# A change to a kernel

A Trainium2 kernel in raw Bass. Each change is traced through the code before it is run; then its result is given, and at the end why.

## The inputs

From the reference program:

~~~python
D_MODEL = 1024
BATCH = 1
SEQ = 512
DEPTH = 2
GRID_W = 64
CTX_LEN = 256
N_MIXERS = 2
N_A_LAYERS = (DEPTH + 1) // 2
N_B_LAYERS = DEPTH // 2
CHUNK = 64
EPS = 1e-6
N_MOD = 6
A_HEADS = 8
A_DK = D_MODEL // 16
A_DV = D_MODEL // 8
A_PROJ = 2 * A_HEADS * A_DK + 2 * A_HEADS * A_DV + 4 * A_HEADS
CONV_W = 5
B_HEADS = 8
B_DK = D_MODEL // B_HEADS
B_DV = D_MODEL // B_HEADS
B_PROJ = 2 * B_HEADS * B_DK + 2 * B_HEADS * B_DV
ROPE_BASE = 10000.0
N_EXPERTS = 16
EXPERT_FF = D_MODEL
CAPACITY_FACTOR = 2
DEPTH_2 = 1
MIX_WIDTH = D_MODEL
DA_HEADS = 4
DA_QK_DIM = 64
DA_V_DIM = 2 * DA_QK_DIM
DA_WIDTH = DA_HEADS * DA_V_DIM
GLA_HEADS = 4
GLA_V_DIM = 64
GLA_K_DIM = GLA_V_DIM // 2
GLA_WIDTH = GLA_HEADS * GLA_V_DIM
GLA_GATE_RANK = 16
GLA_GATE_NORM = 16.0
GLA_CHUNK = 64
POOL_WINDOWS = (2, 4, 8, 16)
POOL_GROUPS = 4
POOL_WIDTH = MIX_WIDTH - DA_WIDTH - GLA_WIDTH
POOL_GROUP_DIM = POOL_WIDTH // POOL_GROUPS
DA_Q_COLS = DA_HEADS * 2 * DA_QK_DIM
DA_V_COLS = DA_WIDTH
def setup_inputs(seed=0):
    out = dict(first_inputs(seed))
    for name, value in second_inputs(seed + 1).items():
        if name != "x":
            out[name + "_2"] = value
    return out
def setup_inputs(seed=0):
    import zlib
    import numpy as np
    out = dict(_drawn_inputs(seed))
    spreads = {}
    factors = {'norm_mix_g': 4.553,
     'norm_ffn_g': 4.888,
     'mlstm_conv_b': 8.0,
     'mlstm_igate_b': 8.0,
     'mlstm_head_norm_g': 5.833,
     'ret_group_norm_g': 8.0,
     'lambda_vecs_2': 5.166,
     'gla_gate_b_2': 5.596}
    for name, (base, spread) in spreads.items():
        noise = np.random.default_rng([zlib.crc32(name.encode()), seed]).standard_normal(out[name].shape)
        drawn = base * np.exp(spread * noise) if base else spread * noise
        out[name] = jnp.asarray(drawn.astype(out[name].dtype))
    for name, factor in factors.items():
        out[name] = (out[name] * factor).astype(out[name].dtype)
    return out
~~~

## The kernel

This version passes the check below. Parts that the changes do not touch are left out, as marked.

~~~python
from contextlib import ExitStack
import numpy as np
import concourse.bass as bass
from concourse import mybir
F32 = mybir.dt.float32
U32 = mybir.dt.uint32
ACT = mybir.ActivationFunctionType
ALU = mybir.AluOpType
AX_X = mybir.AxisListType.X
P = 128
D = 1024
KT = D // P
# ... lines 13 to 15 left out
TT = LT + CT
# ... lines 17 to 20 left out
A_DK, DV = 64, 128
CONV_W = 5
EXPERTS = 16
# ... lines 24 to 63 left out
class Steps:
    def __init__(self, eng, sem, at=0):
        self.eng, self.sem, self.at = eng, sem, at
    def __call__(self, ins):
        self.at += 1
        ins.then_inc(self.sem, 1)
# ... lines 70 to 80 left out
        self.ident = sb("ident", [P, P])
# ... lines 82 to 87 left out
def square_sums(ctx, nc, K, name, parts, ready, sq=None):
# ... lines 89 to 105 left out
class Feed:
# ... lines 107 to 110 left out
        self.sig = Signals(nc, name)
        self.landed = [self.sig[f"landed_{s}"] for s in range(4)]
# ... lines 113 to 118 left out
    def prefetch(self, sp, ahead=1):
        if self.at + ahead < len(self.layers):
            w = self.layers[self.at + ahead][0]
            pair = 2 * ((self.at + ahead) % 2)
            for s in range(2):
                sp.dma_start(self.slot(s, ahead), w[s]).then_inc(self.landed[pair + s], 16)
    def wait(self, pe, s, i):
        slot = 2 * (self.at % 2) + s
        pe.wait_ge(self.landed[slot], i * 16 + (self.count[slot] + 1) * 16)
    def load(self, sp, c, s):
        w = self.layers[self.at][0]
        sp.dma_start(self.slot(s), w[c]).then_inc(self.landed[2 * (self.at % 2) + s], 16)
# ... lines 131 to 133 left out
    def done(self):
        chunks = self.layers[self.at][0].shape[0]
# ... lines 136 to 140 left out
class Modulations:
    def __init__(self, nc, ctx, K, dram, sig, name, parts):
        sb = lambda n, s: ctx.enter_context(nc.sbuf_tensor(f"{name}_{n}", s, F32))
        pb = lambda n, s: ctx.enter_context(nc.psum_tensor(f"{name}_{n}", s, F32))
        self.K, self.dram, self.sig, self.parts = K, dram, sig, parts
# ... lines 146 to 148 left out
    def load(self, eng, first=0, end=None):
        for n in range(first, len(self.parts) if end is None else end):
            layer, part = self.parts[n]
            if n >= 1:
                eng.wait_ge(self.sig["ada_product"], n)
            eng.dma_start(self.w[:], self.dram["ada_w"][layer, part]).then_inc(self.sig["ada_landed"], 16)
    def products(self, pe, n):
        sig = self.sig
        pe.wait_ge(sig["ada_landed"], 16 * (n + 1))
        if n >= 1:
            pe.wait_ge(sig["ada_mod"], n)
        for k in range(KT):
            for c in range(4):
                mm = pe.matmul(self.ps[32 * c:32 * c + 32, 0:D // 4], self.K.cond[:, k], self.w[:, k, c * 256:(c + 1) * 256],
                               start=(k == 0), stop=(k == KT - 1))
        mm.then_inc(sig["ada_product"], 1)
        pe.wait_ge(sig["ada_row"], n + 1)
        for b in range(2):
            mm = pe.transpose(self.ps_t[:, b * P:(b + 1) * P], self.row[:, b * P:(b + 1) * P], self.K.ident[:])
        mm.then_inc(sig["ada_turned"], 1)
    def evacuate(self, dve, n):
        sig, K = self.sig, self.K
        layer, part = self.parts[n]
# ... lines 172 to 177 left out
        for r in range(2):
            out = K.mod[:, layer, r, part * KT:(part + 1) * KT, 0].rearrange("p (c b) -> p c b", b=2)
            ins = dve.tensor_tensor(out, turned[:, :, :, r], bias, ALU.add)
        if part in (1, 4):
            ins.then_inc(sig["ada_scale"], 1)
            dve.wait_ge(sig["ada_scale"], sum(p in (1, 4) for _, p in self.parts[:n + 1]))
            g = VEC_AT["norm_mix_g" if part == 1 else "norm_ffn_g"] + layer * KT
            for r in range(2):
                ins = dve.scalar_tensor_tensor(K.gain[:, layer, part // 3, r, :, 0],
                                               K.mod[:, layer, r, part * KT:(part + 1) * KT, 0], 1.0,
                                               K.vec[:, g:g + KT, 0], ALU.add, ALU.mult)
        ins.then_inc(sig["ada_mod"], 1)
def first_stage(nc, K, dram, prefetch):
    sig = Signals(nc, "first")
    with ExitStack() as ctx:
# ... lines 193 to 195 left out
        with nc.Block() as block:
            @block.sync
            def _(sp):
                sp.dma_start(K.vec[:, :, 0], dram["vec"]).then_inc(sig["vec"], 16)
                sp.dma_start(K.ident[:], dram["ident"]).then_inc(sig["ident"], 16)
# ... lines 201 to 205 left out
            def _(act):
                act.wait_ge(sig["vec"], 16)
                act.wait_ge(sig["cleared"], 1)
                for r, who in enumerate(("c", "c_ctx")):
                    ins = act.activation(K.cond[:, :, r], K.cols(who, KT), ACT.Silu)
                ins.then_inc(sig["cond"], 1)
# ... lines 212 to 217 left out
            def _(pe):
                pe.wait_ge(sig["cond"], 1)
                pe.wait_ge(sig["ident"], 16)
                mods.products(pe, 0)
                mods.products(pe, 1)
# ... lines 223 to 229 left out
def dense(nc, K, dram, name, feed, rhs, segments, evacuate, by_token=0, setup=None, engine="vector", mods=(),
          beside=None):
    w, kt, cols = feed.layers[feed.at]
    chunks = w.shape[0]
    per_chunk = by_token or cols // P
    per_round = 2 * per_chunk
    rounds = chunks // 2
    sig = Signals(nc, name)
# ... lines 238 to 243 left out
    with ExitStack() as ctx:
        ps = ctx.enter_context(nc.psum_tensor(f"{name}_ps", [P, 2, 1024], F32))
        side = Modulations(nc, ctx, K, dram, sig, name, mods) if mods else None
        tile_done, psum_free = sig["tile_done"], sig["psum_free"]
        with nc.Block() as block:
            @block.sync
            def _(sp):
                other(sp, "sync", 0)
                if rounds > 1:
                    with sp.Fori(1, rounds) as i:
# ... lines 254 to 256 left out
                if chunks % 2:
                    sp.wait_ge(tile_done, (rounds - 1) * per_round + per_chunk)
                    feed.load(sp, chunks - 1, 0)
# ... lines 260 to 267 left out
            def _(pe):
                def products(i, s):
                    feed.wait(pe, s, i)
                    ring = feed.slot(s)
                    for m in range(per_chunk):
                        t = s * per_chunk + m
                        pe.wait_ge(psum_free, i * per_round + t + 1)
                        if by_token:
                            for k in range(kt):
                                mm = pe.matmul(ps[:, t % 2, 0:cols], rhs[:, k, m * P:(m + 1) * P], ring[:, k],
                                               start=(k == 0), stop=(k == kt - 1))
                        else:
                            for a, b in segments:
                                for k in range(kt):
                                    mm = pe.matmul(ps[:, t % 2, a:b], ring[:, k, m * P:(m + 1) * P],
                                                   rhs[:, k, a:b], start=(k == 0), stop=(k == kt - 1))
                        mm.then_inc(tile_done, 1)
                other(pe, "tensor", 0)
                for n, (c0, c1) in enumerate(zip(cuts, cuts[1:])):
                    with pe.Fori(c0, c1) as i:
                        for s in range(2):
                            products(i, s)
                    if mods:
                        side.products(pe, n)
                if chunks % 2:
                    products(rounds, 0)
                other(pe, "tensor", 1)
            def evacuation(eng):
                if setup:
                    setup(eng, sig)
                eng.sem_inc(psum_free, 2)
# ... lines 299 to 305 left out
                for n, (c0, c1) in enumerate(zip(cuts, cuts[1:])):
                    with eng.Fori(c0, c1) as i:
# ... lines 308 to 311 left out
                if chunks % 2:
# ... lines 313 to 331 left out
def norm_stage(nc, K, name, out, segments, gain, shift, prefetch=None, again=False):
    T = segments[-1][1]
    sig = Signals(nc, name)
    with ExitStack() as ctx:
        rstd = ctx.enter_context(nc.sbuf_tensor(f"{name}_rstd", [P, TOK], F32))
        ps = ctx.enter_context(nc.psum_tensor(f"{name}_ps", [P, 1024], F32))
# ... lines 338 to 340 left out
        with nc.Block() as block:
# ... lines 342 to 349 left out
            def _(act):
                act.wait_ge(sig["summed"], 1)
                act.activation(rstd[:, 0:T], ps[:, 0:T], ACT.Sqrt, bias=K.col("eps"), scale=1.0 / D).then_inc(sig["root"], 1)
                if shift:
                    for k in range(KT):
                        act.wait_ge(sig["scaled"], k + 1)
                        for r, (a, b) in enumerate(segments):
# ... lines 357 to 365 left out
            def _(dve):
# ... lines 367 to 369 left out
                for k in range(KT):
                    for r, (a, b) in enumerate(segments):
                        ins = dve.scalar_tensor_tensor(out[:, k, a:b], K.x[:, k, a:b], gain(r, k), rstd[:, a:b],
                                                       ALU.mult, ALU.mult)
                    ins.then_inc(sig["scaled"], 1)
    sig.release()
def modulated_norm(nc, K, name, layer, part, segments, prefetch=None):
    norm_stage(nc, K, name, K.h, segments,
               lambda r, k: K.gain[:, layer, part, r, k, :],
               lambda r, k: K.mod[:, layer, r, 3 * part * KT + k, :], prefetch)
# ... lines 380 to 383 left out
def add_gated(K, segments, layer, part):
    def evacuate(dve, sig, n, ps, done):
        for r, (a, b) in enumerate(segments):
            ins = dve.scalar_tensor_tensor(K.x[:, n, a:b], ps[:, a:b], K.mod[:, layer, r, (3 * part + 2) * KT + n, :],
                                           K.x[:, n, a:b], ALU.mult, ALU.add)
            if b == segments[-1][1]:
                ins.then_inc(done, 1)
    return evacuate
def log_sigmoid_on_vector(dve, steps, sig, key, z, y, s, t, out, scale=1.0):
    steps(dve.scalar_tensor_tensor(y, z, -1.0, z, ALU.mult, ALU.max))
    dve.sem_inc(sig[key + "_abs"], 1)
# ... lines 395 to 408 left out
def route(nc, K, dram, layer, nt, streams, router, router_landed, ids):
    name = f"route{layer}"
    T = nt * P
    sig = Signals(nc, name)
    with ExitStack() as ctx:
        sb = lambda n, s, t=F32: ctx.enter_context(nc.sbuf_tensor(f"{name}_{n}", s, t))
        logits_t = sb("logits_t", [EXPERTS, T])
        aff = sb("aff", [P, nt, EXPERTS])
        top, total = sb("top", [P, nt]), sb("total", [P, nt])
        work = sb("work", [EXPERTS, T])
        best = sb("best", [EXPERTS, 96])
        found = sb("found", [EXPERTS, 96], U32)
        place = sb("place", [EXPERTS, 96])
        lists = sb("lists", [EXPERTS, 5, P])
        h_tok = sb("h_tok", [P, nt, D])
        zero = sb("zero", [P, D])
        pb = lambda n, s: ctx.enter_context(nc.psum_tensor(f"{name}_{n}", s, F32))
        ps_t = pb("pst", [P, 4, 512])
        ps_l = pb("psl", [P, 512])
        ps_a = pb("psa", [P, 1024])
        by_tok = ps_l[:, 0:nt * EXPERTS].rearrange("p (t e) -> p t e", e=EXPERTS)
        turned = ps_l[:, 0:5 * EXPERTS].rearrange("p (n e) -> p n e", e=EXPERTS)
        h_rows, acc_lat, acc_ctx = (dram[n + str(layer)] for n in ("h_rows", "acc_lat", "acc_ctx"))
        acc = [acc_lat.rearrange("(t p a) c -> p t (a c)", p=P, a=2), acc_ctx.rearrange("(t p a) c -> p t (a c)", p=P, a=4)]
        with nc.Block() as block:
            @block.sync
            def _(sp):
                sp.wait_ge(sig["zero"], 1)
                stores = 0
                for r, (t0, t1, _, _) in enumerate(streams):
# ... lines 439 to 447 left out
            def _(pe):
                pe.wait_ge(router_landed, 16)
                for k in range(KT):
                    for g in range(nt // 2):
                        mm = pe.matmul(ps_a[32 * g:32 * g + EXPERTS, 0:2 * P], router[:, k], K.h[:, k, 2 * g * P:2 * (g + 1) * P],
                                       start=(k == 0), stop=(k == KT - 1))
                mm.then_inc(sig["logits"], 1)
                def turn_h(u):
                    if u >= 4:
                        pe.wait_ge(sig["h_copied"], u - 3)
                    for q in range(4):
                        k = (u % 2) * 4 + q
                        mm = pe.transpose(ps_t[:, u % 4, q * P:(q + 1) * P],
                                          K.h[:, k, (u // 2) * P:(u // 2 + 1) * P], K.ident[:])
# ... lines 462 to 465 left out
                for tt in range(nt):
                    mm = pe.transpose(by_tok[:, tt], logits_t[:, tt * P:(tt + 1) * P], K.ident[0:EXPERTS, 0:EXPERTS])
# ... lines 468 to 471 left out
                for tt in range(nt):
                    mm = pe.transpose(ps_a[0:EXPERTS, tt * P:(tt + 1) * P], aff[:, tt], K.ident[:])
                mm.then_inc(sig["aff_turned"], 1)
                pe.wait_ge(sig["lists"], 1)
                for n in range(5):
                    mm = pe.transpose(turned[:, n], lists[:, n], K.ident[0:EXPERTS, 0:EXPERTS])
                mm.then_inc(sig["turned"], 1)
            @block.scalar
            def _(act):
                for u in range(2 * nt):
                    act.wait_ge(sig["h_turned"], u + 1)
                    act.activation(h_tok[:, u // 2, (u % 2) * 512:(u % 2 + 1) * 512], ps_t[:, u % 4],
                                   ACT.Copy).then_inc(sig["h_copied"], 1)
# ... lines 485 to 488 left out
            def _(dve):
                step = Steps(dve, sig["dve"])
                dve.wait_ge(sig["logits"], 1)
                for g in range(nt // 2):
                    ins = dve.tensor_copy(logits_t[:, 2 * g * P:2 * (g + 1) * P], ps_a[32 * g:32 * g + EXPERTS, 0:2 * P])
                ins.then_inc(sig["logits_out"], 1)
# ... lines 495 to 497 left out
                dve.tensor_tensor(aff[:], by_tok, top[:].unsqueeze(2).to_broadcast([P, nt, EXPERTS]),
# ... lines 499 to 502 left out
                dve.tensor_tensor(aff[:], aff[:], total[:].unsqueeze(2).to_broadcast([P, nt, EXPERTS]),
                                  ALU.mult).then_inc(sig["aff"], 1)
                step(dve.memset(lists[:], 0.0))
                dve.wait_ge(sig["aff_turned"], 1)
                step(dve.tensor_copy(work[:], ps_a[0:EXPERTS, 0:T]))
                for t0, t1, s0, s1 in streams:
                    row = work[:, t0 * P:t1 * P]
                    for s in range(s0, s1, 8):
                        step(dve.max(best[:, s:s + 8], row))
                        step(dve.max_index(found[:, s:s + 8], best[:, s:s + 8], row))
                        if s + 8 < s1:
                            step(dve.match_replace(row, best[:, s:s + 8], row, -1.0))
                for r, (t0, t1, s0, s1) in enumerate(streams):
                    n, parts = s1 - s0, P // (s1 - s0)
                    step(dve.tensor_copy(place[:, s0:s1], found[:, s0:s1]))
                    step(dve.tensor_scalar(lists[:, 0, s0:s1], place[:, s0:s1], float(t0 * P), None, ALU.add))
                    for q in range(parts):
                        step(dve.tensor_scalar(lists[:, 1 + r, q * n:(q + 1) * n], place[:, s0:s1], float(parts), float(q),
                                               ALU.mult, ALU.add))
                        step(dve.tensor_copy(lists[:, 3 + r, q * n:(q + 1) * n], best[:, s0:s1]))
                dve.sem_inc(sig["lists"], 1)
                dve.wait_ge(sig["turned"], 1)
                dve.tensor_copy(ids["rows"][:], turned[:, 0:3])
                dve.tensor_copy(ids["gates"][:, :, :, 0], turned[:, 3:5])
    sig.release()
def experts_stage(nc, K, dram, layer, segments):
    nt = LT if len(segments) == 1 else TT
    both = nt == TT
    ns = CAP_LAT + (CAP_CTX if both else 0)
    name = f"moe{layer}"
# ... lines 533 to 538 stand in the diff
        gates = sb("gates", [P, 2, EXPERTS, 1])
        SLOTS = 12
        ring = sb("ring", [P, SLOTS, 2, D])
# ... lines 542 to 551 stand in the diff
            sbs = lambda n, s: sub.enter_context(nc.sbuf_tensor(f"{name}_{n}", s, F32))
            rows = sbs("rows", [P, D])
            xs = sbs("xs", [P, 2, KT, P])
            silu_l, silu_c = sbs("silu_l", [P, HALF]), sbs("silu_c", [P, QUARTER])
            hid_l, hid_c = sbs("hid_l", [P, HALF]), sbs("hid_c", [P, QUARTER])
# ... lines 557 to 673 stand in the diff
            acc_tok = sub.enter_context(nc.sbuf_tensor(f"{name}_acc", [P, nt, D], F32))
            ps = sub.enter_context(nc.psum_tensor(f"{name}_acc_ps", [P, 8, 512], F32))
            units = [(r, dt) for r in range(len(streams)) for dt in range(KT)]
            squares, sums = square_sums(sub, nc, K, f"{name}_sum", [(dt, streams[r][0] * P, streams[r][1] * P) for r, dt in units],
                                        lambda eng, sig, u: eng.wait_ge(sig["summed"], u + 1))
            with nc.Block() as block:
                block.scalar(lambda act: squares(act, sig))
                block.gpsimd(lambda pool: sums(pool, sig))
                @block.sync
                def _(sp):
                    sp.dma_start(acc_tok[:, 0:LT], acc_lat.rearrange("(t p a) c -> p t (a c)", p=P, a=2)).then_inc(sig["lat"], 16)
                    if both:
                        sp.dma_start(acc_tok[:, LT:TT], acc_ctx.rearrange("(t p a) c -> p t (a c)", p=P, a=4)).then_inc(sig["ctx"], 16)
                @block.tensor
                def _(pe):
                    for u, (r, dt) in enumerate(units):
                        t0, t1, _, _ = streams[r]
                        pe.wait_ge(sig[("lat", "ctx")[r]], 16)
                        if u >= 8:
                            pe.wait_ge(sig["summed"], u - 7)
                        for tt in range(t0, t1):
                            mm = pe.transpose(ps[:, u % 8, (tt - t0) * P:(tt - t0 + 1) * P], acc_tok[:, tt, dt * P:(dt + 1) * P],
                                              K.ident[:])
                        mm.then_inc(sig["turned"], 1)
                @block.vector
                def _(dve):
                    for u, (r, dt) in enumerate(units):
                        t0, t1, _, _ = streams[r]
                        dve.wait_ge(sig["turned"], u + 1)
                        xv = K.x[:, dt, t0 * P:t1 * P]
                        dve.scalar_tensor_tensor(xv, ps[:, u % 8, 0:(t1 - t0) * P], K.mod[:, layer, r, 5 * KT + dt, :], xv,
# ... lines 705 to 711 left out
def runs(tiles):
    out = []
    for t in tiles:
        if out and out[-1][1] == t:
            out[-1] = (out[-1][0], t + 1)
        else:
            out.append((t, t + 1))
# ... lines 719 to 730 left out
def mlstm_gates(nc, ctx, K, dram, gate_rows, gate_tok, v):
# ... lines 732 to 735 left out
    ps = ctx.enter_context(nc.psum_tensor("gates_ps", [P, 1024], F32))
# ... lines 737 to 748 left out
    def turn(pe, sig):
        pe.wait_ge(sig["m_exp"], 1)
        for u, kind in enumerate((0, 2)):
            for tt in range(TT):
                mm = pe.transpose(turned[:, u * TT + tt], gate_rows[:, kind, tt * P:(tt + 1) * P], K.ident[0:R, 0:R])
# ... lines 754 to 759 left out
    def chain(dve, sig):
# ... lines 761 to 765 left out
        for kind, (t, bias) in enumerate(((ig, "ig_b"), (fg, "fg_b"))):
            for d in range(2):
                rows = slice(32 * d, 32 * d + HEADS)
                at = 32 * (2 * kind + d)
                for seg, (a, b) in enumerate(BOTH):
# ... lines 771 to 777 left out
        for d in range(2):
            rows = slice(32 * d, 32 * d + HEADS)
            for seg, (a, b) in enumerate(BOTH):
# ... lines 781 to 783 left out
        dve.sem_inc(sig["rows"], 1)
# ... lines 785 to 790 left out
def mlstm_attention(nc, K, dram, qk, v, gate_rows, gate_tok, y):
    sig = Signals(nc, "mlstm")
    with ExitStack() as ctx:
# ... lines 794 to 799 left out
        part = sb("part", [P, 3, DV])
        ps_s = ctx.enter_context(nc.psum_tensor("mlstm_pss", [P, 2, 1024], F32))
        ps_o = ctx.enter_context(nc.psum_tensor("mlstm_pso", [P, 2, 2, 512], F32))
        out = lambda d, half: ps_o[:, d, half, 0:3 * (DV + 1)].rearrange("p (t c) -> p t c", t=3)
# ... lines 804 to 806 left out
        with nc.Block() as block:
# ... lines 808 to 849 left out
            def _(act):
                for h in range(HEADS):
# ... lines 852 to 854 left out
                    for j in range(TT):
                        for d in range(2):
# ... lines 857 to 860 left out
                            ins = act.activation(blocks(h, d, j, j, j + 1), diag[:, h % 2, 2 * j + d], ACT.Exp)
                        ins.then_inc(sig["exp"], 1)
            @block.vector
            def _(dve):
                dve.wait_ge(sig["mask"], 16)
                count = Steps(dve, sig["dve"])
                def normalise(h, half):
                    for d in range(2):
                        dve.wait_ge(sig["mixed"], 2 * TT * h + 6 * (half + 1))
                        em = gate_tok[:, TT + 3 * half:TT + 3 * half + 3, 32 * d + h]
                        count(dve.scalar_tensor_tensor(den[:, d], out(d, half)[:, :, DV], -1.0, em, ALU.mult, ALU.max))
                        count(dve.tensor_tensor(den[:, d], out(d, half)[:, :, DV], den[:, d], ALU.max))
                        count(dve.reciprocal(den[:, d], den[:, d]))
                        by = den[:, d].unsqueeze(2).to_broadcast([P, 3, DV])
                        yv = y[:, 3 * half:3 * half + 3, h * DV:(h + 1) * DV]
                        if d == 0:
                            count(dve.tensor_tensor(yv, out(d, half)[:, :, 0:DV], by, ALU.mult))
                        else:
                            count(dve.tensor_tensor(part[:], out(d, half)[:, :, 0:DV], by, ALU.mult))
                            count(dve.tensor_tensor(yv, yv, part[:], ALU.add))
                        dve.sem_inc(sig["normalised"], 1)
# ... lines 882 to 891 left out
                for h in range(HEADS):
                    if h + 1 < HEADS:
                        form_diagonals(h + 1)
                    for j in range(TT):
                        dve.wait_ge(sig["scores"], TT * h + j + 1)
                        dve.wait_ge(sig["exp"], TT * h + j + 1)
                        for d in range(2):
                            for i0, i1 in runs(tiles_seen(d, j)):
                                bl = blocks(h, d, j, i0, i1)
                                ins = dve.scalar_tensor_tensor(bl, ps_s[:, j % 2, i0 * P:i1 * P], A_DK ** -0.5, bl,
                                                               ALU.mult, ALU.mult)
                        ins.then_inc(sig["weighted"], 1)
# ... lines 904 to 911 left out
def mlstm_finish(nc, K, y, o, out, prefetch):
    sig = Signals(nc, "mfin")
    with ExitStack() as ctx:
# ... lines 915 to 917 left out
        ps = ctx.enter_context(nc.psum_tensor("mfin_ps", [P, 2, 1024], F32))
        with nc.Block() as block:
# ... lines 920 to 946 left out
            def _(pe):
                pe.wait_ge(sig["scaled"], TT)
                for h in range(HEADS):
                    if h >= 2:
                        pe.wait_ge(sig["gated"], h - 1)
                    for tt in range(TT):
                        mm = pe.transpose(ps[:, h % 2, tt * P:(tt + 1) * P], y[:, tt, h * DV:(h + 1) * DV], K.ident[:])
# ... lines 954 to 971 left out
def mlstm_projections(nc, K, dram, qk, v, o, gate_rows, gate_tok):
    with ExitStack() as ctx:
# ... lines 974 to 981 left out
        def evacuate(dve, sig, n, ps, done):
# ... lines 983 to 988 left out
            dve.sem_inc(done, 1)
# ... lines 990 to 1001 left out
        def silu(act, sig):
            for n in range(KT):
                act.wait_ge(sig["conv"], n * 7 + 8)
                act.activation(qk[:, n], qk[:, n], ACT.Silu, bias=K.col("conv_b", n))
# ... lines 1006 to 1012 left out
        with ExitStack() as sub:
            gates = mlstm_gates(nc, sub, K, dram, gate_rows, gate_tok, v)
# ... lines 1015 to 1018 left out
    S, R = sq.shape[1], rstd.shape[1]
# ... lines 1020 to 1047 left out
def column_norm(nc, K, name, units, ones, count):
    sig = Signals(nc, name)
    with ExitStack() as ctx:
        sq = ctx.enter_context(nc.sbuf_tensor(f"{name}_sq", [P, 2, LAT], F32))
        rstd = ctx.enter_context(nc.sbuf_tensor(f"{name}_rstd", [P, 2, LAT], F32))
        ps = ctx.enter_context(nc.psum_tensor(f"{name}_ps", [P, 2, 512], F32))
# ... lines 1054 to 1059 left out
def rotate_and_centre(nc, ctx, dram, q, k, v):
# ... lines 1061 to 1071 left out
    def turn(dve, sig):
# ... lines 1073 to 1081 left out
        for u, x in enumerate(units):
# ... lines 1083 to 1086 left out
            dve.sem_inc(sig["rotated"], 1)
    return {"gpsimd": (load, None), "vector": (turn, None)}
def retention_layer(nc, K, dram):
    SCALE = DV ** -0.5
    NL, NC = 7 * P, 5 * P
    with ExitStack() as ctx:
# ... lines 1093 to 1109 left out
        def evacuate_g(act, sig, n, ps, done):
            act.activation(g[:, n], ps[:, 0:LAT], ACT.Silu).then_inc(done, 1)
# ... lines 1112 to 1114 left out
        sig = Signals(nc, "ret")
        with ExitStack() as sub:
            sbs = lambda n, s: sub.enter_context(nc.sbuf_tensor(f"reta_{n}", s, F32))
# ... lines 1118 to 1127 left out
            ps_s = sub.enter_context(nc.psum_tensor("ret_pss", [P, 4, 512], F32))
            ps_y = sub.enter_context(nc.psum_tensor("ret_psy", [P, 2, 512], F32))
            ps_n = sub.enter_context(nc.psum_tensor("ret_psn", [P, 512], F32))
            with nc.Block() as block:
# ... lines 1132 to 1165 left out
                def _(act):
# ... lines 1167 to 1179 left out
                    for h in range(HEADS):
                        if h >= 1:
                            act.wait_ge(sig["weighted"], TT * h)
                        act.activation(lat_w[:], later, ACT.Copy, scale=logg[:, h:h + 1]).then_inc(sig["lat_later"], 1)
# ... lines 1184 to 1196 left out
                def _(dve):
                    step = Steps(dve, sig["dve"])
                    log_sigmoid_on_vector(dve, step, sig, "g", K.cols("decay_logit", 16), la[:], lb[:], lc[:], logg[:])
                    dve.sem_inc(sig["logg"], 1)
                    dve.wait_ge(sig["tables"], 80)
                    def gate(h):
                        dve.wait_ge(sig["squared"], h + 1)
                        step(dve.scalar_tensor_tensor(y[:, h], ps_y[:, h % 2], K.col("ret_gn_g", h), g[:, h], ALU.mult,
                                                      ALU.mult))
                        dve.sem_inc(sig["copied"], 1)
                    def normalise(h):
# ... lines 1208 to 1210 left out
                        dve.sem_inc(sig["normed"], 1)
                    for h in range(HEADS):
# ... lines 1213 to 1215 left out
                        dve.sem_inc(sig["lat_log"], 1)
# ... lines 1217 to 1239 left out
def hybrid_attention(nc, K, dram, f, v, out):
    sig = Signals(nc, "da")
    H = DA_HEADS
    NB = 5 * P
    with ExitStack() as ctx:
# ... lines 1245 to 1253 left out
        ps_s = ctx.enter_context(nc.psum_tensor("da_pss", [P, 2, 512], F32))
# ... lines 1255 to 1259 left out
        with nc.Block() as block:
# ... lines 1261 to 1313 left out
            def copy_turned(act, u):
# ... lines 1315 to 1318 left out
                act.activation(wt[:, u % 2, 0:i + 1].rearrange("p j c -> p (j c)"), ps_t[:, u % 2, 0:(i + 1) * P],
                               ACT.Copy).then_inc(sig["turned_out"], 1)
# ... lines 1321 to 1334 left out
            def _(dve):
# ... lines 1336 to 1339 left out
                dve.sem_inc(sig["lam_sums"], 1)
# ... lines 1341 to 1351 left out
                for u, (h, i) in enumerate(units):
                    for m in range(2):
# ... lines 1354 to 1364 left out
                        dve.sem_inc(sig["top"], 1)
# ... lines 1366 to 1378 left out
def hybrid_preparation(nc, ctx, K, dram, f, H, pooled):
    sb = lambda n, s: ctx.enter_context(nc.sbuf_tensor(f"hprep_{n}", s, F32))
    pb = lambda n, s: ctx.enter_context(nc.psum_tensor(f"hprep_{n}", s, F32))
# ... lines 1382 to 1398 left out
    def products(pe, sig):
        pe.wait_ge(sig["tables"], 96)
        for k in range(KT):
            mm = pe.matmul(ps_z[0:GLA_RANK, 0], w_lr[:, k], K.h[:, k, 0:LAT], start=(k == 0), stop=(k == KT - 1))
        mm.then_inc(sig["rank"], 1)
        pe.wait_ge(sig["rank_out"], 1)
        pe.matmul(ps_z[:, 1], gate_w[:], lr[:], start=True, stop=True).then_inc(sig["z"], 1)
        norm["tensor"](pe, sig)
# ... lines 1407 to 1434 left out
    def pool_means(pool, sig):
# ... lines 1436 to 1457 left out
        pool.sem_inc(sig["pooled"], 1)
    return {"sync": (load, None), "tensor": (products, pool_product), "scalar": (roots, None),
            "vector": (decays, pool_scale), "gpsimd": (pool_means, None)}
def gated_linear_attention(nc, K, dram, f, v, out, H, heads_out):
    sig = Signals(nc, "gla")
# ... lines 1463 to 1465 left out
    with ExitStack() as ctx:
# ... lines 1467 to 1475 left out
        ps_a = ctx.enter_context(nc.psum_tensor("gla_psa", [P, GLA_HEADS, 512], F32))
        ps_u = ctx.enter_context(nc.psum_tensor("gla_psu", [P, 2, 512], F32))
# ... lines 1478 to 1480 left out
        with nc.Block() as block:
# ... lines 1482 to 1516 left out
            def _(act):
# ... lines 1518 to 1522 left out
                act.activation(k_tok[:].rearrange("p t c -> p (t c)"), ps_u[:, 0], ACT.Copy).then_inc(sig["k_tok"], 1)
                norm["scalar"](act, sig)
            @block.vector
            def _(dve):
# ... lines 1527 to 1531 left out
                dve.sem_inc(sig["decayed"], 1)
                step(dve.memset(state[:, 0], 0.0))
                for n in range(N):
                    dve.wait_ge(sig["outer"], n + 1)
                    dve.tensor_tensor(grown[:, n], ps_u[:, n % 2, 0:W], heads[:], ALU.mult).then_inc(sig["grown"], 1)
# ... lines 1537 to 1540 left out
                dve.sem_inc(sig["states"], 1)
# ... lines 1542 to 1550 left out
def hybrid_block(nc, K, dram, out):
    def add(dve, sig, n, ps, done):
        dve.tensor_tensor(K.x[:, n, 0:LAT], ps[:, 0:LAT], K.x[:, n, 0:LAT], ALU.add).then_inc(done, 1)
    with ExitStack() as ctx:
# ... lines 1555 to 1564 left out
        def evacuate_v(act, c, tt, ps, done):
            act.activation(v[:, tt, bass.ds(c * CHUNK_COLS, CHUNK_COLS)], ps, ACT.Copy).then_inc(done, 1)
# ... lines 1567 to 1576 left out
    with ExitStack() as ctx:
# ... lines 1578 to 1581 left out
        def evacuate_gate(act, sig, n, ps, done):
            act.activation(ff[:, n], ps[:, 0:LAT], ACT.Silu).then_inc(done, 1)
# ... lines 1584 to 1596 left out
        K = Kept(nc, ctx)
# ... lines 1598 to 1676 left out
    for layer in range(DEPTH):
# ... lines 1678 to 1700 left out
def kernel(**inputs):
# ... lines 1702 to 1705 left out
    dram = {n: nc.dram_tensor(f"in_{n}", v.shape, F32, kind="ExternalInput").ap() for n, v in arrays.items()}
    for layer in range(DEPTH):
        for n, shape in (("h_rows", (TOK if layer == 0 else LAT, D)), ("acc_lat", (2 * LAT, D // 2)), ("acc_ctx", (4 * CTX, D // 4))):
            dram[f"{n}{layer}"] = nc.dram_tensor(f"{n}{layer}", shape, F32).ap()
# ... lines 1710 to 1716 left out
~~~

## The check

Each version is built for the chip and then run in the instruction-level simulator with its race detector on. The run must end, and the outputs must be finite and agree with the reference within bounds. A version can fail by a data race, a semaphore race, a deadlock, NaN or inf, wrong values, a read of memory that it has not written, or a refusal by the build. The simulator fills memory that was never written with NaN and refuses most reads of bytes that still belong to an earlier tile.

## Change 1, to the kernel above

~~~diff
--- before.py
+++ after.py
@@ -533,6 +533,16 @@
     streams = [(0, LT, 0, CAP_LAT)] + ([(LT, TT, CAP_LAT, ns)] if both else [])
     h_rows, acc_lat, acc_ctx = (dram[n + str(layer)] for n in ("h_rows", "acc_lat", "acc_ctx"))
     HALF, QUARTER = D // 2, D // 4
+    GATE, UP, DOWN = 0, 1, 2
+    order = [(0, GATE)]
+    for e in range(EXPERTS):
+        order.append((e, UP))
+        if e + 1 < EXPERTS:
+            order.append((e + 1, GATE))
+        order.append((e, DOWN))
+    first_chunk = {what: 4 * n for n, what in enumerate(order)}
+    source = [e * 12 + 4 * part + c for e, part in order for c in range(4)]
+    used_up = lambda e, part: first_chunk[e, part] + 4
     with ExitStack() as ctx:
         sb = lambda n, s, t=F32: ctx.enter_context(nc.sbuf_tensor(f"{name}_{n}", s, t))
         rows_id = sb("rows_id", [P, 3, EXPERTS], U32)
@@ -542,10 +552,12 @@
         sig = Signals(nc, name)
         landed = [sig[f"w_landed_{s}"] for s in range(SLOTS)]
         router = sb("router", [P, KT, EXPERTS])
+        def load_chunk(sp, n):
+            sp.dma_start(ring[:, n % SLOTS], dram[f"experts{layer}"][source[n]]).then_inc(landed[n % SLOTS], 16)
         def first_expert(sp):
             sp.dma_start(router[:], dram["router"][layer]).then_inc(sig["router"], 16)
-            for s in range(SLOTS):
-                sp.dma_start(ring[:, s], dram[f"experts{layer}"][s]).then_inc(landed[s], 16)
+            for n in range(SLOTS):
+                load_chunk(sp, n)
         modulated_norm(nc, K, f"n{layer}b", layer, 1, segments, first_expert)
         route(nc, K, dram, layer, nt, streams, router, sig["router"], {"rows": rows_id, "gates": gates})
         with ExitStack() as sub:
@@ -557,117 +569,158 @@
             hid_t = sbs("hid_t", [P, 6, P])
             y_l, y_c = sbs("y_l", [P, HALF]), sbs("y_c", [P, QUARTER])
             pb = lambda n, s: sub.enter_context(nc.psum_tensor(f"{name}_{n}", s, F32))
-            ps_g, ps_u, ps_cg, ps_cu = (pb(n, [P, 512]) for n in ("psg", "psu", "pscg", "pscu"))
-            ps_x, ps_h = pb("psx", [P, KT, P]), pb("psh", [P, 8, P])
+            ps_lat = [pb(n, [P, 512]) for n in ("psg", "psu", "psd")]
+            ps_gu, ps_x, ps_h = pb("psgu", [P, 2, QUARTER]), pb("psx", [P, KT, P]), pb("psh", [P, 8, P])
+            ps_ctx = [ps_gu[:, 0], ps_gu[:, 1], ps_h[:, 6:8].rearrange("p b t -> p (b t)")]
             NH = 6 if both else 4
-            def products(pe, e, part, par):
-                for c in range(4):
-                    s = 4 * part + c
-                    pe.wait_ge(landed[s], e * 16 + 16)
+            def lat_pass(pe, e, part, chunks):
+                for c in chunks:
+                    n = first_chunk[e, part] + c
+                    pe.wait_ge(landed[n % SLOTS], 16 * (n // SLOTS + 1))
                     for m in range(2):
                         k = 2 * c + m
                         for half in range(2):
-                            lhs = xs[:, par, k, 0:64] if part < 2 else hid_t[:, k % 4, 64 * (k // 4):64 * (k // 4) + 64]
-                            mm = pe.matmul((ps_g, ps_u, ps_u)[part][64 * half:64 * half + 64, :], lhs,
-                                           ring[:, s, m, half * HALF:(half + 1) * HALF],
+                            lhs = xs[:, e % 2, k, 0:64] if part != DOWN else hid_t[:, k % 4, 64 * (k // 4):64 * (k // 4) + 64]
+                            mm = pe.matmul(ps_lat[part][64 * half:64 * half + 64, :], lhs,
+                                           ring[:, n % SLOTS, m, half * HALF:(half + 1) * HALF],
                                            start=(k == 0), stop=(k == KT - 1))
-                    if both:
-                        for m in range(2):
-                            k = 2 * c + m
-                            for q in range(4):
-                                lhs = xs[:, par, k, 64:96] if part < 2 else hid_t[:, 4 + k % 2, 32 * (k // 2):32 * (k // 2) + 32]
-                                mm = pe.matmul((ps_cg, ps_cu, ps_cu)[part][32 * q:32 * q + 32, 0:QUARTER], lhs,
-                                               ring[:, s, m, q * QUARTER:(q + 1) * QUARTER],
-                                               start=(k == 0), stop=(k == KT - 1))
+                    if not both:
+                        mm.then_inc(sig["w_used"], 1)
+            def ctx_pass(pe, e, part):
+                for c in range(4):
+                    n = first_chunk[e, part] + c
+                    for m in range(2):
+                        k = 2 * c + m
+                        for q in range(4):
+                            lhs = xs[:, e % 2, k, 64:96] if part != DOWN else hid_t[:, 4 + k % 2, 32 * (k // 2):32 * (k // 2) + 32]
+                            mm = pe.matmul(ps_ctx[part][32 * q:32 * q + 32], lhs,
+                                           ring[:, n % SLOTS, m, q * QUARTER:(q + 1) * QUARTER],
+                                           start=(k == 0), stop=(k == KT - 1))
                     mm.then_inc(sig["w_used"], 1)
             def turn_rows(pe, e):
-                pe.wait_ge(sig["gathered"], (e + 1) * 16)
-                pe.wait_ge(sig["xs"], e + 1)
+                pe.wait_ge(sig["gathered"], 16 * (e + 1))
+                if e >= 1:
+                    pe.wait_ge(sig["xs"], e)
                 for k in range(KT):
                     mm = pe.transpose(ps_x[:, k], rows[:, k * P:(k + 1) * P], K.ident[:])
                 mm.then_inc(sig["rows_turned"], 1)
+            def turn_hidden(pe, e):
+                pe.wait_ge(sig["hid"], e + 1)
+                if e >= 1:
+                    pe.wait_ge(sig["hid_t"], e)
+                for b in range(NH):
+                    mm = pe.transpose(ps_h[:, b], hid_l[:, b * P:(b + 1) * P] if b < 4 else
+                                      hid_c[:, (b - 4) * P:(b - 3) * P], K.ident[:])
+                mm.then_inc(sig["hid_turned"], 1)
             with nc.Block() as block:
                 @block.sync
                 def _(sp):
-                    with sp.Fori(1, EXPERTS) as e:
-                        for s in range(SLOTS):
-                            sp.wait_ge(sig["w_used"], e * SLOTS + s + 1)
-                            sp.dma_start(ring[:, s], dram[f"experts{layer}"][e * SLOTS + s]).then_inc(landed[s], 16)
+                    for n in range(SLOTS, len(source)):
+                        sp.wait_ge(sig["w_used"], n - SLOTS + 1)
+                        load_chunk(sp, n)
                 @block.gpsimd
                 def _(pool):
                     pool.memset(rows[:], 0.0).then_inc(sig["rows_clear"], 1)
                     pool.wait_ge(sig["rows_clear"], 1)
-                    pool.sem_inc(sig["y_read"], 1)
                     def gather(e):
                         pool.indirect_dma_start(out=rows[0:ns, :], out_offset=None, in_=h_rows,
                                                 in_offset=bass.IndirectOffsetOnAxis(rows_id[0:ns, 0, e:e + 1], 0)
                                                 ).then_inc(sig["gathered"], 16)
-                    gather(0)
-                    for e in range(EXPERTS):
-                        pool.wait_ge(sig["rows_turned"], e + 1)
-                        gather(min(e + 1, EXPERTS - 1))
+                    def add_up(e):
                         pool.wait_ge(sig["y"], e + 1)
+                        if e >= 1:
+                            pool.wait_ge(sig["added"], 16 * e * len(streams))
                         for r, (acc, y) in enumerate(((acc_lat, y_l), (acc_ctx, y_c))[:len(streams)]):
                             pool.indirect_dma_start(out=acc, out_offset=bass.IndirectOffsetOnAxis(rows_id[:, 1 + r, e:e + 1], 0),
                                                     in_=y[:, :], in_offset=None, compute_op=ALU.add).then_inc(sig["added"], 16)
-                        pool.wait_ge(sig["added"], 16 * (e + 1) * len(streams))
-                        pool.sem_inc(sig["y_read"], 1)
+                    gather(0)
+                    for e in range(EXPERTS):
+                        if e + 1 < EXPERTS:
+                            pool.wait_ge(sig["rows_turned"], e + 1)
+                            gather(e + 1)
+                        if e >= 1:
+                            add_up(e - 1)
+                    add_up(EXPERTS - 1)
+                    pool.wait_ge(sig["added"], 16 * EXPERTS * len(streams))
                 @block.tensor
                 def _(pe):
-                    pe.sem_inc(sig["w_used"], SLOTS)
                     turn_rows(pe, 0)
-                    with pe.Fori(0, EXPERTS // 2) as i:
-                        for par in range(2):
-                            e = i * 2 + par
+                    pe.wait_ge(sig["xs"], 1)
+                    lat_pass(pe, 0, GATE, range(4))
+                    if both:
+                        ctx_pass(pe, 0, GATE)
+                    for e in range(EXPERTS):
+                        last = e == EXPERTS - 1
+                        if not last:
+                            turn_rows(pe, e + 1)
+                        if e >= 1:
+                            pe.wait_ge(sig["hid"], e)
+                        lat_pass(pe, e, UP, range(4))
+                        if both:
+                            ctx_pass(pe, e, UP)
+                        if not last:
                             pe.wait_ge(sig["xs"], e + 2)
-                            products(pe, e, 0, par)
-                            pe.wait_ge(sig["y_out"], e + 1)
-                            products(pe, e, 1, par)
-                            turn_rows(pe, e + 1)
-                            pe.wait_ge(sig["hid"], e + 1)
-                            for b in range(NH):
-                                mm = pe.transpose(ps_h[:, b], hid_l[:, b * P:(b + 1) * P] if b < 4 else
-                                                  hid_c[:, (b - 4) * P:(b - 3) * P], K.ident[:])
-                            mm.then_inc(sig["hid_turned"], 1)
-                            pe.wait_ge(sig["hid_t"], e + 1)
-                            products(pe, e, 2, par)
+                            pe.wait_ge(sig["silu"], (e + 1) * len(streams))
+                            lat_pass(pe, e + 1, GATE, range(2))
+                            turn_hidden(pe, e)
+                            lat_pass(pe, e + 1, GATE, range(2, 4))
+                            if both:
+                                ctx_pass(pe, e + 1, GATE)
+                        else:
+                            turn_hidden(pe, e)
+                        pe.wait_ge(sig["hid_t"], e + 1)
+                        if e >= 1:
+                            pe.wait_ge(sig["y"], e)
+                        lat_pass(pe, e, DOWN, range(4))
+                        if both:
+                            ctx_pass(pe, e, DOWN)
                 @block.scalar
                 def _(act):
-                    act.sem_inc(sig["xs"], 1)
-                    def copy_rows(e, par):
+                    def copy_rows(e):
                         act.wait_ge(sig["rows_turned"], e + 1)
-                        act.activation(xs[:, par].rearrange("p k t -> p (k t)"), ps_x[:].rearrange("p k t -> p (k t)"),
+                        if e >= 2:
+                            act.wait_ge(sig["w_used"], used_up(e - 2, UP))
+                        act.activation(xs[:, e % 2].rearrange("p k t -> p (k t)"), ps_x[:].rearrange("p k t -> p (k t)"),
                                        ACT.Copy).then_inc(sig["xs"], 1)
-                    copy_rows(0, 0)
-                    with act.Fori(0, EXPERTS // 2) as i:
-                        for par in range(2):
-                            e = i * 2 + par
-                            act.wait_ge(sig["w_used"], (e + 1) * SLOTS + 4)
-                            act.activation(silu_l[:], ps_g[:], ACT.Silu).then_inc(sig["silu"], 1)
-                            if both:
-                                act.activation(silu_c[:], ps_cg[:, 0:QUARTER], ACT.Silu).then_inc(sig["silu"], 1)
-                            copy_rows(e + 1, 1 - par)
-                            act.wait_ge(sig["hid_turned"], e + 1)
-                            act.activation(hid_t[:, 0:NH].rearrange("p b t -> p (b t)"),
-                                           ps_h[:, 0:NH].rearrange("p b t -> p (b t)"), ACT.Copy).then_inc(sig["hid_t"], 1)
+                    def gate(e):
+                        act.wait_ge(sig["w_used"], used_up(e, GATE))
+                        if e >= 1:
+                            act.wait_ge(sig["hid"], e)
+                        act.activation(silu_l[:], ps_lat[GATE][:], ACT.Silu).then_inc(sig["silu"], 1)
+                        if both:
+                            act.activation(silu_c[:], ps_ctx[GATE], ACT.Silu).then_inc(sig["silu"], 1)
+                    def copy_hidden(e):
+                        act.wait_ge(sig["hid_turned"], e + 1)
+                        if e >= 1:
+                            act.wait_ge(sig["w_used"], used_up(e - 1, DOWN))
+                        act.activation(hid_t[:, 0:NH].rearrange("p b t -> p (b t)"),
+                                       ps_h[:, 0:NH].rearrange("p b t -> p (b t)"), ACT.Copy).then_inc(sig["hid_t"], 1)
+                    copy_rows(0)
+                    gate(0)
+                    for e in range(EXPERTS):
+                        if e + 1 < EXPERTS:
+                            copy_rows(e + 1)
+                        copy_hidden(e)
+                        if e + 1 < EXPERTS:
+                            gate(e + 1)
                 @block.vector
                 def _(dve):
-                    dve.sem_inc(sig["y_out"], 1)
-                    with dve.Fori(0, EXPERTS) as e:
-                        dve.wait_ge(sig["w_used"], (e + 1) * SLOTS + 8)
+                    for e in range(EXPERTS):
+                        dve.wait_ge(sig["w_used"], used_up(e, UP))
                         dve.wait_ge(sig["silu"], (e + 1) * len(streams))
-                        ins = dve.tensor_tensor(hid_l[:], silu_l[:], ps_u[:], ALU.mult)
+                        if e >= 1:
+                            dve.wait_ge(sig["hid_turned"], e)
+                        ins = dve.tensor_tensor(hid_l[:], silu_l[:], ps_lat[UP][:], ALU.mult)
                         if both:
-                            ins = dve.tensor_tensor(hid_c[:], silu_c[:], ps_cu[:, 0:QUARTER], ALU.mult)
+                            ins = dve.tensor_tensor(hid_c[:], silu_c[:], ps_ctx[UP], ALU.mult)
                         ins.then_inc(sig["hid"], 1)
-                        dve.wait_ge(sig["w_used"], (e + 1) * SLOTS + 12)
-                        dve.wait_ge(sig["y_read"], e + 1)
-                        ins = dve.tensor_scalar(y_l[:], ps_u[:], gates[:, 0, e, :], None, ALU.mult)
+                        dve.wait_ge(sig["w_used"], used_up(e, DOWN))
+                        if e >= 1:
+                            dve.wait_ge(sig["added"], 16 * e * len(streams))
+                        ins = dve.tensor_scalar(y_l[:], ps_lat[DOWN][:], gates[:, 0, e, :], None, ALU.mult)
                         if both:
-                            ins = dve.tensor_scalar(y_c[:], ps_cu[:, 0:QUARTER], gates[:, 1, e, :], None, ALU.mult)
+                            ins = dve.tensor_scalar(y_c[:], ps_ctx[DOWN], gates[:, 1, e, :], None, ALU.mult)
                         ins.then_inc(sig["y"], 1)
-                        dve.wait_ge(sig["y"], e + 1)
-                        dve.sem_inc(sig["y_out"], 1)
         sig.release()
         sig = Signals(nc, f"{name}_sum")
         with ExitStack() as sub:
~~~

### Trace

1. The diff, hunk by hunk.
 - Hunk 1 adds `order`, `first_chunk`, `source` and `used_up`: Python indices over 16 experts × 3 parts × 4 chunks = 192.
 - Hunk 2 adds `load_chunk`: `ring` slot `n % 12` and semaphore `landed[n % 12]`. The first 12 chunks are preloaded.
 - Hunk 3, PSUM: `ps_lat` (3 tensors), `ps_gu`, `ps_x`, `ps_h`, and the views `ps_ctx`.
 - Hunk 3, PE: `lat_pass`, `ctx_pass`, `turn_rows`, `turn_hidden`. GATE of e+1 now runs before DOWN of e.
 - Hunk 3, SP, Pool, ACT, DVE: loops unrolled. Waits on `w_used`, `xs` and `added` are renumbered, and waits on `hid`, `hid_t`, `silu` and `y` are added. `y_out` and `y_read` are removed.

2. Chunk order. `order` = G0, U0, G1, D0, U1, G2, D1, ..., U15, D15, which is 48 entries. `first_chunk` is G0=0, U0=4, G1=8, D0=12, U1=16, and D15=188 last. PE finishes passes as G0, U0, G1, D0, U1, and so on. With `both`, `w_used` counts in `ctx_pass`, otherwise in `lat_pass`; the order is the same either way. `source` for U0 is 4..7 and for G1 is 12..15, matching the old `e * SLOTS + s` with `s = 4 * part + c`. The indices agree.

3. Weight ring. Chunk 12 (D0) goes to slot 0 after `w_used` >= 1, when chunk 0 was consumed. PE waits `16 * (n // SLOTS + 1)`, which is 32 for n=12. The last load, n=191, waits `w_used` >= 180 and PE waits for 256. Each slot has one DMA in flight, because a reload needs `w_used`, which follows PE's own wait on the earlier landing. In `both`, `lat_pass` waits for all four chunks before `ctx_pass` reads them. This closes.

4. PSUM space. Three tensors of 2 KiB, `ps_gu` 2×256×4 = 2 KiB, `ps_x` 4 KiB and `ps_h` 4 KiB sum to 16 KiB, all eight banks. The former set also came to 16 KiB. The views are 256 columns each: GATE and UP are the two halves of the single `ps_gu` bank, and DOWN is columns 256..511 of the second `ps_h` bank.

5. Accumulation flags in shared banks. Does `start` of one group clear another's bits mid-sum? `ctx_pass(e, UP)` ends before `ctx_pass(e + 1, GATE)` starts, both on PE. Within a pass the four `q` groups use separate 32-partition quadrants. The split GATE lat pass is left open across `turn_hidden`, but that writes `ps_h`, not the GATE bank. DOWN's ctx pass comes after the transposes into `ps_h`. No group is damaged.

6. Rows. Pool gathers 0, then waits `rows_turned` >= 1 before gather 1. `turn_rows(1)` waits `gathered` 32 and `xs` >= 1. `copy_rows(2)` overwrites `xs[:, 0]` after `used_up(0, UP)` = 8; GATE of expert 0 was earlier, so no reader remains. For e=15, `turn_rows` runs at e=14 after gather(15). `rows` is cleared before gather 0. Closed.

7. Deadlock, trip e=1. PE needs `gathered` 48 for `turn_rows(2)`; Pool issues gather(2) at its trip 1, after trip 0, which needs no `y`. At e=2, gather(3) comes after `add_up(0)`, which needs `y` >= 1, already due from D0. PE's G(e+1) waits `xs` e+2, from `copy_rows(e+1)`, which needs `rows_turned` e+2, given at the top of PE's trip. `turn_hidden(e)` waits `hid` e+1, which needs U(e) and `silu` of e; both are earlier. ACT's `copy_hidden(e)` precedes `gate(e+1)`, and PE does not need `gate(e+1)` until after its UP pass of trip e+1. On the last trip DVE waits `used_up(15, DOWN)` = 192 and Pool waits for 512 in layer 0. No cycle.

8. `y_l`, `y_c` and `added`. DVE writes y for e after `added` reaches 16·e·streams; Pool issues scatter e after the same count and after `y` e+1. So both streams of the earlier expert have landed, and partial increments cannot satisfy a later threshold. Accumulating DMAs into the same rows are serialised, as the Trainium skill's DMA page demands of accumulates. Removing `y_out` leaves PE's DOWN to wait `y` >= e, which covers the read of `ps_lat[DOWN]`.

9. SBUF reuse. `hid_l` is rewritten after `hid_turned` >= e; `silu_l` after `hid` >= e; `hid_t` after `used_up(e - 1, DOWN)`. All are ordered.

10. `ps_h` second bank. PE's DOWN ctx of e follows `hid_t` e+1, so ACT's read of blocks 0..5 is finished. DVE reads DOWN of e before its next `hid` instruction, and `turn_hidden(e + 1)` waits `hid` e+2. VectorE's queue is strict FIFO, and the y increment rides on the last read. ACT's next read follows those transposes. Closed.

11. `ps_gu` bank, read by ACT for GATE and by DVE for UP, written by PE for both. Four of the pairings:
 - PE GATE e+1 against DVE UP e: `turn_hidden(e)`'s wait on `hid` e+1 precedes `ctx_pass(e + 1, GATE)`. Ordered.
 - ACT GATE e+1 against DVE UP e: `act.wait_ge(sig["hid"], e)` inside `gate`, with its own index. Ordered.
 - DVE UP e against ACT GATE e: DVE waits `silu` (e+1)·2. Ordered.
 - PE UP e against ACT GATE e: is there any wait?

12. That fourth pairing at e=0, layer 0 (`both`). After `ctx_pass(pe, 0, GATE)`, `w_used` is 4, which frees ACT's `gate(0)` to run `act.activation(silu_c[:], ps_ctx[GATE], ACT.Silu)`. PE goes on: `turn_rows(1)` waits `gathered` 32 and `xs` 1, where `xs` 1 is `copy_rows(0)`, before `gate(0)` on ACT. Then come `lat_pass(0, UP)` with only `landed` waits, and `ctx_pass(0, UP)` with none. The wait `pe.wait_ge(sig["silu"], (e + 1) * len(streams))` stands after `ctx_pass(pe, e, UP)`, so it comes too late.

13. A middle trip, e=5. PE's waits between G5 and U5's ctx pass are `hid_t` 5, `y` 5 (trip 4), `gathered` 112, `xs` 6 and `hid` 5. `hid_t` 5 is `copy_hidden(4)`, just before `gate(5)` on ACT; `xs` 6 is `copy_rows(5)`, also before it. `hid` 5 needs silu of expert 4 only. Pool's gather(6) follows `rows_turned` 6. Nothing carries completion of `gate(5)`. Trip 15 lacks it likewise.

14. What that means. PE writes columns 256..511 on all four quadrants while ACT may read columns 0..255 on the same quadrants. The bytes are disjoint, so a byte-level view sees no clash. The PSUM page of the Trainium skill says TensorE writing while ScalarE reads one bank × quadrant collides even at disjoint columns. The former `ps_cg` and `ps_cu` each had a bank. In time, ACT's two short reads normally finish during the 16 wide matmuls of `lat_pass(e, UP)`, so an actual overlap is unlikely; the missing edge is still real.

15. Weighing. Deadlock, ring, accumulation and space all close. One fault remains: PE's UP ctx writes share a bank with ACT's GATE ctx read, and no semaphore orders them in any layer-0 trip. It would be met first at expert 0. The forecast is a race reported as a PSUM bank conflict. The doubt is that the two touch different columns and are usually far apart in time, so a check by bytes or by actual overlap would let it through.

Verdict before the run: it fails with a data race (chance of passing: 42 in 100).

### Result

The version failed with a data race.

~~~text
PsumBankConflict: PSUM bank conflict (core 0): PE WRITE(moe0_psgu) and the earlier Activation READ(moe0_psgu) both use PSUM bank 3, partitions 0-31, and nothing orders them: the earlier instruction is Activation instruction #277 and engine PE is only synchronized with Activation instructions through #275.
Prior Instruction I-7320 : ACT Activation out=[dt.float32@moe0_silu_c_set:[[256, 128], [1, 256]]] in=[dt.float32@moe0_psgu_set:[[512, 128], [1, 256]], 0, 1, 0] func=ActivationFunctionType.Silu  update:S[moe0_silu]++1
Current Instruction I-4547 :  PE Matmult out=[dt.float32@moe0_psgu_set+256:[[512, 32], [1, 256]]] in=[dt.float32@moe0_ring_set+8192:[[24576, 128], [1, 256]], dt.float32@moe0_xs_set+64:[[2048, 128], [1, 32]]] start_tensor_calc=True stop_tensor_calc=False tile_size=(128, 32) tile_position=(0, 0) 
~~~

## Trying a fix

Step 12 found it: PE's `ctx_pass(pe, 0, UP)` writes `moe0_psgu` at +256 while Activation #277, the `silu_c` read, is unordered; PE knows only #275, `copy_rows(0)`. The existing `silu` wait must precede `ctx_pass`; there it also still guards the next GATE writes.

~~~diff
--- before.py
+++ after.py
@@ -657,9 +657,9 @@
                             pe.wait_ge(sig["hid"], e)
                         lat_pass(pe, e, UP, range(4))
+                        pe.wait_ge(sig["silu"], (e + 1) * len(streams))
                         if both:
                             ctx_pass(pe, e, UP)
                         if not last:
                             pe.wait_ge(sig["xs"], e + 2)
-                            pe.wait_ge(sig["silu"], (e + 1) * len(streams))
                             lat_pass(pe, e + 1, GATE, range(2))
                             turn_hidden(pe, e)
~~~

Both increments of `gate(e)` now precede every UP write to the shared bank, trip 15 included. No cycle arises: `gate(e)` needs GATE of e, `hid` e and `copy_hidden(e - 1)`, all supplied before the wait. Counts and PSUM space are unchanged. The remaining risk is a fault the first one hid, most likely in the shared second `ps_h` bank, where DVE's DOWN read is ordered only through its next `hid`. Chance of passing: 85 in 100.

The patched version passed the check.

The run confirms the cure at every trip of this build, though the patched version was not run on a chip. ACT's read of GATE now precedes PE's `ctx_pass(pe, e, UP)`. What goes is the chance for those two to overlap; `lat_pass(pe, e, UP, range(4))` keeps its own. With one stream, the last trip gains a wait that it does not need. The forecast's fear for `ps_h` did not show. No other place needs mending.

## Why change 1 failed

The message's rule is bank by partitions, not bytes, and the PSUM page of the Trainium skill says the same of disjoint columns: TensorE writing and ScalarE reading one bank × quadrant must not coincide. In the old kernel `ps_cg` and `ps_cu` had a bank each, so UP could be written while GATE was read.

The page makes an overlap on the chip a hardware error, but likely timing (16 wide matmuls between) separates the two; the harm is possible and not run.

The trace in hindsight. The forecast before the first run was right. Steps 11 to 13 decided it: step 12 saw that the `silu` wait "comes too late", and step 14 applied the bank rule. Step 13 is false in listing "`y` 5 (trip 4)": at e=4 `pe.wait_ge(sig["y"], e)` waits for 4, and 5 comes only before DOWN of expert 5, after its UP pass. The finding is untouched, since `y` carries nothing from `gate(5)`. Step 1 is false in one detail: Pool's loop was a Python `for` before the change too, so it was not unrolled, while PE's `Fori` was. Step 14's timing estimate was a guess. The result settles step 15's doubt: the checker objects by bank and order, without needing shared bytes. The patched version also bears out step 10: `ps_h` passed with no wait on `y` in `turn_hidden`.

To carry over. When separate PSUM accumulators are packed into one bank, list every pair of engines whose accesses share a 32-partition quadrant of that bank, disjoint columns included, and find for each the waits, direct or through another engine, that put one access after the other.
